# A change to a kernel

A Trainium2 kernel in raw Bass. Each change is traced through the code before it is run; then its result is given, and at the end why.

## The inputs

From the reference program:

~~~python
D_MODEL = 1024
BATCH = 1
SEQ = 256
DEPTH = 1
GRID_W = 64
CTX_LEN = 256
N_MIXERS = 2
N_HEADS = 16
HEAD_DIM = D_MODEL // N_HEADS
NA_MAX_ROWS = 8
NA_COLS = 16
POOL_SIZES = (2, 4, 8, 16)
N_POOL_GROUPS = len(POOL_SIZES)
POOL_GROUP_DIM = D_MODEL // N_POOL_GROUPS
N_EXPERTS = 32
TOP_K = 4
D_EXPERT = D_MODEL
SWIGLU_LIMIT = 7.0
SWIGLU_ALPHA = 1.702
RMS_EPS = 1e-6
N_ATTN_LAYERS = (DEPTH + N_MIXERS - 1) // N_MIXERS
N_POOL_LAYERS = DEPTH // N_MIXERS
kernel_name = 'hybrid_natten_pool_moe_dit'
_drawn_inputs = setup_inputs
def setup_inputs(seed: int = 0) -> dict:
    key = jax.random.key(seed)
    ks = jax.random.split(key, 20)
    f32 = jnp.float32
    D = D_MODEL
    nrm = lambda k, shape, s: jax.random.normal(k, shape, f32) * s
    return {
        'x': nrm(ks[0], (BATCH, SEQ, D), 1.0),
        'c': nrm(ks[1], (BATCH, D), 1.0),
        'ctx': nrm(ks[2], (BATCH, CTX_LEN, D), 1.0),
        'c_ctx': nrm(ks[3], (D,), 1.0),
        'ada_w': nrm(ks[4], (DEPTH, D, 6 * D), 0.5 * D ** -0.5),
        'ada_b': nrm(ks[5], (DEPTH, 6 * D), 0.02),
        'norm_g': 1.0 + nrm(ks[6], (DEPTH, 4, D), 0.05),
        'na_w_qkv': nrm(ks[7], (N_ATTN_LAYERS, D, 3 * D), D ** -0.5),
        'na_w_o': nrm(ks[8], (N_ATTN_LAYERS, D, D), D ** -0.5),
        'na_rpb': nrm(ks[9], (N_ATTN_LAYERS, N_HEADS, 2 * NA_MAX_ROWS - 1, 2 * NA_COLS - 1), 0.1),
        'pool_w': nrm(ks[10], (N_POOL_LAYERS, N_POOL_GROUPS, POOL_GROUP_DIM, POOL_GROUP_DIM), POOL_GROUP_DIM ** -0.5),
        'pool_b': nrm(ks[11], (N_POOL_LAYERS, N_POOL_GROUPS, POOL_GROUP_DIM), 0.02),
        'pool_scale': 1.0 + nrm(ks[12], (N_POOL_LAYERS, D), 0.1),
        'moe_w_router': nrm(ks[13], (DEPTH, D, N_EXPERTS), D ** -0.5),
        'moe_b_router': nrm(ks[14], (DEPTH, N_EXPERTS), 0.01),
        'moe_w_up': nrm(ks[15], (DEPTH, N_EXPERTS, D, 2 * D_EXPERT), D ** -0.5),
        'moe_b_up': nrm(ks[16], (DEPTH, N_EXPERTS, 2 * D_EXPERT), 0.02),
        'moe_w_down': nrm(ks[17], (DEPTH, N_EXPERTS, D_EXPERT, D), D_EXPERT ** -0.5),
        'moe_b_down': nrm(ks[18], (DEPTH, N_EXPERTS, D), 0.02),
    }
def setup_inputs(seed=0):
    import zlib
    import numpy as np
    out = dict(_drawn_inputs(seed))
    spreads = {}
    factors = {'na_rpb': 4.332, 'moe_b_up': 8.0, 'moe_b_down': 8.0, 'moe_b_router': 2.778}
    for name, (base, spread) in spreads.items():
        noise = np.random.default_rng([zlib.crc32(name.encode()), seed]).standard_normal(out[name].shape)
        drawn = base * np.exp(spread * noise) if base else spread * noise
        out[name] = __import__('jax').numpy.asarray(drawn.astype(out[name].dtype))
    for name, factor in factors.items():
        out[name] = (out[name] * factor).astype(out[name].dtype)
    return out
~~~

## The kernel

This version passes the check below. Parts that the changes do not touch are left out, as marked.

~~~python
from contextlib import ExitStack
import concourse.bass as bass
import numpy as np
from concourse import mybir
from concourse.alu_op_type import AluOpType as ALU
F32 = mybir.dt.float32
F32R = mybir.dt.float32r
BF16 = mybir.dt.bfloat16
I32 = mybir.dt.int32
ACT = mybir.ActivationFunctionType
AX = mybir.AxisListType
P = 128
D = 1024
TOK = 256
CTX = 256
KC = D // P
HEADS, HD = 16, 64
# ... lines 18 to 27 left out
HALF = 512
RING = 12
ADA0, QK, VV, ADA1, ADA2, WO, EXP = 0, 8, 16, 20, 28, 36, 40
PER, UPS = 6, 4
BIAS_SLOTS, BIAS_ROWS = 10, 6
def build(nc, x, c, ctx_in, c_ctx, ada_w, ada_b, norm_g, w_qkv, w_o, rpb, w_router, b_router,
          w_up, b_up, w_down, b_down, out):
    with ExitStack() as st:
# ... lines 36 to 40 left out
        def sem(name):
            return st.enter_context(nc.semaphore(name))
        pair = [st.enter_context(nc.psum_tensor(f"pair{i}", [P, 2, HALF], F32)) for i in range(4)]
        bank = [pair[i // 2][:, i % 2, :] for i in range(8)]
# ... lines 45 to 60 left out
        qT = q_mem[:, :].rearrange("p (k t) -> p k t", k=KC)
        h2 = q_mem[:, :].rearrange("p (t d) -> p t d", t=2)
        v_round = also("v_round", [P, 4 * D])
        v_mem = sb("v_mem", [P, 4 * D])
        v = v_mem[:, :].rearrange("p (t d) -> p t d", t=4)
        xT = v_mem[:, 0:512].rearrange("p (j s) -> p j s", j=4)
        glu = v_mem[:, 512:1024]
        lin = v_mem[:, 1024:1536]
        sig = v_mem[:, 1536:2048]
        act = v_mem[:, 2048:2560]
        aT = v_mem[:, 2560:3072].rearrange("p (j s) -> p j s", j=4)
        y_high, y_low = v_round[:, 3072:3584], hT_low_mem[:, 512:1024]
        combT = v_round[:, 3584:3840].rearrange("p (t s) -> p t s", t=2)
        comb_gates = v_mem[:, 3840:4096]
        wr2 = v_mem[:, 3072:3328].rearrange("p (k e) -> p k e", k=KC)
        wr_shift = v_mem[:, 3328:3584].rearrange("p (k e) -> p k e", k=KC)
# ... lines 77 to 82 stand in the diff
        for i in range(4):
            mod_high.append(also(f"mod_high{i}", [P, D]))
            mod.append(sb(f"mod{i}", [P, D]))
# ... lines 86 to 89 left out
        gain_high = also("gain_high", [P, D])
        gain = sb("gain", [P, D])
        adab = sb("adab", [P, 3, HALF])
# ... lines 93 to 103 left out
        ident = sb("ident", [P, P])
        ones = sb("ones", [P, P])
        before = sb("before", [P, P])
# ... lines 107 to 112 left out
        condT = sb("condT", [P, KC, 32])
        gcol = sb("gcol", [P, 2 * KC])
        ada_rows = sb("ada_rows", [2 * KC, P])
        scol, hcol = sb("scol", [P, 4, 2, 2]), sb("hcol", [P, 4, 2, 2])
# ... lines 117 to 143 left out
        slot_in = [sem(f"slot_in{i}") for i in range(RING)]
        expert_in = [sem(f"expert_in{j}") for j in range(PER)]
        ring_free = sem("ring_free")
        split_step, x_split, ctx_high, ctx_split = sem("split_step"), sem("x_split"), sem("ctx_high"), sem("ctx_split")
# ... lines 148 to 153 stand in the diff
        in_bias = [sem(f"in_bias{i}") for i in range(BIAS_SLOTS)]
        pool_step = sem("pool_step")
        consts = sem("consts")
        dve_step = sem("dve_step")
        adab_zero = sem("adab_zero")
        c_sig, c_silu, c_T, cond_ready = sem("c_sig"), sem("c_silu"), sem("c_T"), sem("cond_ready")
        rows_ready, bc_done = sem("rows_ready"), sem("bc_done")
        bc_dve, bc_act = sem("bc_dve"), sem("bc_act")
        ssq_ready, ms_ready, rstd_ready = sem("ssq_ready"), sem("ms_ready"), sem("rstd_ready")
        mod_ready, tr_done, tr_act = sem("mod_ready"), sem("tr_done"), sem("tr_act")
        proj_done, proj_act, proj_dve = sem("proj_done"), sem("proj_act"), sem("proj_dve")
# ... lines 165 to 184 left out
        aT_low, aT_high, aT_dve, aT_act = sem("aT_low"), sem("aT_high"), sem("aT_dve"), sem("aT_act")
        y_ready, y_split, slot_gates = sem("y_ready"), sem("y_split"), sem("slot_gates")
# ... lines 187 to 193 stand in the diff
            s = (EXP + 2 * j) % RING
            return ring[:, s:s + 2, :].rearrange("p s n -> p (s n)")
        def proj_here(eng, i):
            if i % 8 == 7:
                eng.wait_ge(split_used, i + 1)
            else:
                eng.wait_ge(proj_done, i + 1 - i // 8)
        def step_columns(s):
            what, k = s // KC, s % KC
            if what < 2:
                return (QK + k) % RING, slice(D * what, D * what + D)
# ... lines 205 to 207 left out
        def by_row(t):
            return t.rearrange("p (r c) -> p r c", c=GRID_W)
        def backwards(t):
            return by_row(t)[:, :, ::-1]
        def wchunk(n):
            return ring[:, n % RING, :]
        def wpair(n, i):
            return ring[:, (n + i // 2) % RING, D * (i % 2):D * (i % 2) + D]
        def load_bias(eng, h):
            s = h % BIAS_SLOTS
            for half in range(2):
                first = (h * RPB_ROWS + 5 - half) * RPB_COLS + 15 - (GRID_W - 1)
                src = bass.AP(rpb.tensor, first, [[1, GRID_W], [RPB_COLS, BIAS_ROWS], [1, GRID_W]])
                dst = bias[64 * half:64 * half + 64, s, :]
                eng.dma_start(dst.rearrange("p (i c) -> p i c", i=BIAS_ROWS), src).then_inc(in_bias[s], 16)
        def number_of_blocks(eng):
# ... lines 224 to 230 stand in the diff
        BC_AT = [1, 3, 5, 7]
        ADA2_AT = 10
        block = st.enter_context(nc.Block())
        @block.sync
        def _(sp):
            ada_k = ada_w[0].rearrange("(k p) n -> k p n", p=P)
# ... lines 237 to 245 stand in the diff
                    return v_2k[n - VV, :, :, 2048:3072]
                if n < ADA2:
                    return ada_k[n - ADA1, :, 2048:4096]
                if n < WO:
                    return ada_k[n - ADA2, :, 4096:6144]
                return wo_2k[n - WO, :, :, :]
            def load(n):
                if n >= RING:
                    sp.wait_ge(ring_free, n - RING + 1)
                src = source(n)
                dst = wchunk(n)
                if len(src.shape) == 3:
                    dst = dst.rearrange("p (k n) -> p k n", k=2)
# ... lines 259 to 267 stand in the diff
                load_bias(sp, h)
            for n in range(ADA1, WO):
                load(n)
            for h in range(BIAS_SLOTS, HEADS):
                sp.wait_ge(bias_used, 2 * ((h - BIAS_SLOTS) // 2 + 1))
                load_bias(sp, h)
# ... lines 274 to 277 left out
            def load_expert(e, j):
                src = (up_2k[bass.ds(e, 1), j] if j < UPS else down_4k[bass.ds(e, 1), j - UPS])
                sp.dma_start(expert_chunk(j), src.rearrange("a p n -> (a p) n")).then_inc(expert_in[j], 16)
            def expert(e, blocks_before):
                for j in range(PER):
                    sp.wait_ge(ring_free, blocks_before * PER + (EXP - PER + j + 1))
                    load_expert(e, j)
            for j in range(PER):
                sp.wait_ge(ring_free, EXP - RING + 2 * j + 2)
                load_expert(0, j)
            sp.wait_ge(tables_ready, 1)
# ... lines 289 to 291 left out
            for t in range(2):
                for i in range(2):
                    h = slice(HALF * i, HALF * i + HALF)
                    sp.wait_ge(fin_ready, 2 * t + (i + 1))
                    sp.dma_start(out[0][P * t:P * t + P, h], tmp[:, t, h]).then_inc(out_done, 16)
            sp.wait_ge(out_done, 64)
        @block.gpsimd
        def _(pool):
# ... lines 300 to 302 left out
            g.memset(ident[:, :], 0.0).then_inc(pool_step, 1)
# ... lines 304 to 315 left out
            g.affine_select(out=ident[:, :], in_=ident[:, :], compare_op=ALU.not_equal, fill=1.0, base=0,
# ... lines 317 to 319 left out
            def powers(k, cols):
                pool.wait_ge(ms_ready, k + 1)
# ... lines 322 to 332 stand in the diff
                       allow_small_or_imprecise_dtypes=True).then_inc(pool_step, 1)
            pool.wait_ge(pool_step, 4)
# ... lines 335 to 337 left out
            g.tensor_scalar(qcol[:, :], qcol[:, :], -float(WIN // 2), 0.0, ALU.add, ALU.max).then_inc(pool_step, 1)
            pool.wait_ge(pool_step, 6)
            g.tensor_scalar(qcol[:, :], qcol[:, :], float(GRID_W - WIN), 0.0, ALU.min, ALU.add).then_inc(pool_step, 1)
# ... lines 341 to 343 left out
            g.tensor_scalar(wtmp[:, 0, :], wmask[:, :], 0.0, NEG, ALU.is_lt, ALU.mult).then_inc(pool_step, 1)
            g.tensor_scalar(wtmp[:, 1, :], wmask[:, :], float(WIN - 1), NEG, ALU.is_gt, ALU.mult).then_inc(pool_step, 1)
# ... lines 346 to 351 stand in the diff
                                h_high[j][:, :, TOK:2 * TOK], ALU.subtract).then_inc(ctx_split, 1)
            def gain_row(i):
# ... lines 354 to 357 left out
                pool.dma_start(gain[:, :], norm_g[0][i:i + 1, :].to_broadcast([P, D])).then_inc(in_gain, 16)
            def mask_bias(h):
# ... lines 360 to 362 left out
                g.tensor_tensor(rows8, rows8, wmask[:, :].unsqueeze(1).to_broadcast([P, BIAS_ROWS, GRID_W]),
                                ALU.add).then_inc(bias_ready, 1)
# ... lines 365 to 367 left out
            for m in range(DUOS):
                pool.wait_ge(sum_inv, m + 1)
                for j in range(2):
                    pr = probs[2 * (m % 2) + j]
                    g.tensor_scalar(pr, pr, rinv[:, m % 2, j:j + 1], 1.0, ALU.mult, ALU.mult).then_inc(prob_ready, 1)
# ... lines 373 to 377 left out
            for k in range(2, 6):
                powers(k, 1)
            powers(6, 1)
            powers(7, 1)
        @block.scalar
        def _(sc):
            s = nc.scalar
            sc.dma_start(crow[0:KC, :], c.rearrange("a (k p) -> (a k) p", p=P)).then_inc(in_c, 16)
            sc.dma_start(crow[KC:2 * KC, :], c_ctx.rearrange("(k p) -> k p", p=P)).then_inc(in_c, 16)
# ... lines 387 to 394 stand in the diff
            sc.wait_ge(cond_ready, 1)
# ... lines 396 to 421 stand in the diff
                    s.activation(v[:, (i - 16) // 2, 0:HALF], bank[i % 8][:, :], ACT.Copy).then_inc(proj_act, 1)
            def take_shift2(i):
                sc.wait_ge(bc_done, 2 + i + 1)
                s.activation(shift2[:, HALF * i:HALF * i + HALF], bank[7][:, :], ACT.Copy).then_inc(bc_act, 1)
# ... lines 426 to 432 left out
            def take_probsT(m):
                sc.wait_ge(pT_done, m + 1)
                if m >= 2:
                    sc.wait_ge(o_done, m - 1)
                a = 2 * (m % 2)
# ... lines 438 to 444 stand in the diff
                    sc.dma_start(ada_rows[k:k + 4, :], adab[row:row + 1, g, :].rearrange("a (m p) -> a m p", p=P)).then_inc(in_rows, 16)
            for m in range(DUOS):
# ... lines 447 to 459 left out
            def take_x1T(t, half):
                i = 2 * t + half
                sc.wait_ge(x1T_done, i + 1)
                s.activation(x1T[:, 4 * half:4 * half + 4, P * t:P * t + P], bank[i][:, :].rearrange("p (k t) -> p k t", k=4),
                             ACT.Copy).then_inc(x1T_ready, 1)
            def take_part_logit(t):
                sc.wait_ge(part_logit_done, t + 1)
                s.activation(part_logit[:, t, :], bank[4 + 2 * t][:, 0:P], ACT.Copy).then_inc(part_logit_ready, 1)
# ... lines 468 to 472 left out
            for t in range(2):
                if t == 1:
                    sc.wait_ge(ssq_ready, 7)
                for i in range(2):
                    if (t, i) != (1, 1):
                        sc.wait_ge(wo_done, 2 * t + i + 1)
                    else:
                        sc.wait_ge(ring_free, EXP)
# ... lines 481 to 494 left out
            def take_xe(b):
                sc.wait_ge(gather_done, b + 1)
                s.activation(xe, bank[3][:, :], ACT.Copy).then_inc(xe_ready, 1)
            def take_xT(b):
                sc.wait_ge(xeT_done, b + 1)
                s.activation(xT, bank[3][:, :].rearrange("p (j s) -> p j s", j=4), ACT.Copy).then_inc(xT_ready, 1)
            take_xe(0)
            sc.wait_ge(gT_done, 1)
            s.activation(gT, bank[7][0:E, 0:TOK], ACT.Copy).then_inc(gT_ready, 1)
            take_xT(0)
            sc.wait_ge(rT_done, 1)
            s.activation(rT, bank[7][0:E, 0:TOK], ACT.Copy).then_inc(rT_ready, 1)
            def block_step(b, is_first=False):
# ... lines 508 to 511 left out
                s.activation(comb_gates, bank[4][:, 0:TOK], ACT.Copy, accum_out=gate_slot[:, :]).then_inc(slot_gates, 1)
                sc.wait_ge(glu_ready, b + 1)
                s.activation(sig, glu, ACT.Sigmoid, scale=ALPHA).then_inc(sig_ready, 1)
                take_xe(b + 1)
                sc.wait_ge(aT_high, b + 1)
                s.activation(aT[:, 2:4, :], bank[4][:, 0:TOK].rearrange("p (j s) -> p j s", j=2),
                             ACT.Copy).then_inc(aT_act, 1)
                take_xT(b + 1)
                sc.wait_ge(ring_free, b * PER + (EXP + PER))
# ... lines 521 to 523 left out
                s.activation(y_high, bank[2][:, :], ACT.Copy, scale=gate_slot[:, 0:1]).then_inc(y_ready, 1)
# ... lines 525 to 534 left out
        def _(ve):
            d = nc.vector
            steps = [0]
            def step(ins):
                ins.then_inc(dve_step, 1)
# ... lines 540 to 545 stand in the diff
            ve.wait_ge(pool_step, 2)
            ve.wait_ge(consts, 9)
            d.tensor_scalar(sel[:, 0, :], ones[:, :], 1.0, pmod[:, 0:1], ALU.subtract, ALU.is_equal)
# ... lines 549 to 580 stand in the diff
                    d.tensor_scalar(h, h, scol[:, k % 4, k // 4, part:part + 1], hcol[:, k % 4, k // 4, part:part + 1],
                                    ALU.mult, ALU.add).then_inc(mod_dve, 1)
            def split_x(j):
                ve.wait_ge(mod_dve, j + 1)
                ve.wait_ge(mod_act, j + 1)
                h = hT[:, 2 * j:2 * j + 2, 0:TOK]
                step(d.tensor_copy(h_high[j][:, :, 0:TOK], h))
                d.tensor_tensor(hT_low[:, 2 * j:2 * j + 2, 0:TOK], h, h_high[j][:, :, 0:TOK], ALU.subtract).then_inc(x_split, 1)
            def high_ctx(j):
                ve.wait_ge(mod_dve, 4 + j + 1)
                ve.wait_ge(mod_act, 4 + j + 1)
                d.tensor_copy(h_high[j][:, :, TOK:2 * TOK], hT[:, 2 * j:2 * j + 2, TOK:2 * TOK]).then_inc(ctx_high, 1)
            def split_weights(s):
                if s < 8:
                    chunk_here(ve, QK + s)
                elif s >= 16 and s % 2 == 0:
                    chunk_here(ve, VV + (s - 16) // 2)
                if s >= 2:
                    ve.wait_ge(split_used, s - 1)
                slot, cols = step_columns(s)
                w = ring[:, slot, cols]
                step(d.tensor_copy(w_high[s % 2], w))
                d.tensor_tensor(ring_low[:, slot, cols], w, w_high[s % 2], ALU.subtract).then_inc(w_split, 1)
            def take_projections(what):
# ... lines 605 to 630 stand in the diff
                for k in range(1, KC):
                    split_weights(8 * what + k)
            take_projections(2)
            def make_gate1(i):
                ve.wait_ge(in_gain, 16)
                ve.wait_ge(bc_done, i + 1)
                h = slice(HALF * i, HALF * i + HALF)
                d.tensor_tensor(gate1[:, h], bank[7][:, :], gain[:, h], ALU.mult).then_inc(bc_dve, 1)
            def scores(m):
# ... lines 640 to 644 left out
                d.tensor_tensor(sl, sl, bias[:, b0:b0 + 2, 2 * GRID_W * (1 - t):2 * GRID_W * (1 - t) + 256], ALU.add).then_inc(bias_used, 1)
# ... lines 646 to 654 left out
            def take_o(p):
                ve.wait_ge(o_done, 2 * p + 2)
                d.tensor_copy(by_row(oT[:, p, :]), backwards(bank[6][:, 0:TOK])).then_inc(o_ready, 1)
# ... lines 658 to 672 left out
            def scale_router():
# ... lines 674 to 677 left out
                d.tensor_tensor(wr2, wr[:, :, :], scale2_col.unsqueeze(2).to_broadcast([P, KC, E]), ALU.mult).then_inc(wr_ready, 1)
                step(d.tensor_tensor(wr_shift, wr[:, :, :], shift2_col.unsqueeze(2).to_broadcast([P, KC, E]), ALU.mult))
                d.tensor_scalar(ident4, slot_no[:, 0, 0:E], pmod[:, 0:1], 1.0, ALU.subtract, ALU.is_equal)
                d.tensor_reduce(wr_sum, wr_shift.rearrange("p k e -> p e k"), AX.X, ALU.add).then_inc(wr_ready, 1)
            scale_router()
            ve.wait_ge(in_gain, 32)
            for i in range(2):
                ve.wait_ge(bc_done, 4 + i + 1)
                h = slice(HALF * i, HALF * i + HALF)
                d.scalar_tensor_tensor(scale2[:, h], bank[i][:, :], 1.0, gain[:, h], ALU.add, ALU.mult).then_inc(bc_dve, 1)
# ... lines 688 to 695 left out
            for i in range(2):
                ve.wait_ge(bc_done, 6 + i + 1)
                h = slice(HALF * i, HALF * i + HALF)
                d.tensor_tensor(gate2[:, h], bank[2 + i][:, :], gain[:, h], ALU.mult).then_inc(bc_dve, 1)
            logit, top, rest, gate_e, mask = (small[:, 2 * i:2 * i + 2, :] for i in (0, 1, 3, 4, 5))
            def choose(t):
# ... lines 702 to 706 left out
                d.tensor_scalar(nmax[:, 0, t:t + 1], top[:, t, 0:1], -1.0, None, ALU.mult).then_inc(exp_gate_in, 1)
# ... lines 708 to 712 left out
            for t in range(2):
                for i in range(2):
                    ve.wait_ge(ssq_ready, 5 + 3 * t + i)
                    h = slice(HALF * i, HALF * i + HALF)
                    d.tensor_tensor(tmp[:, t, h], bank[4 + 2 * t + i][:, :], gate1[:, h], ALU.mult).then_inc(mx_used, 1)
# ... lines 718 to 720 left out
                if t == 1:
                    ve.wait_ge(logit0_done, 1)
                    d.tensor_tensor(logit0, bank[3][:, 0:E], br[:, :], ALU.add).then_inc(logit0_ready, 1)
                ve.wait_ge(rstd_ready, 3 + 2 * t)
                d.scalar_tensor_tensor(x1[:, t, :], tmp[:, t, :], rstd[:, 2 + 2 * t, 0:1], x1[:, t, :],
                                       ALU.mult, ALU.add).then_inc(x1_ready, 1)
# ... lines 727 to 749 left out
            def make_bsel(b):
                d.tensor_copy(bsel, owner3[:, bass.ds(b, 1)].to_broadcast([3 * E, SLOTS])).then_inc(bsel_ready, 1)
            make_pick(rank_e, 0)
            for t in range(2):
# ... lines 754 to 758 left out
                d.tensor_scalar(gate_e2[:, t, :], gate_e[:, t, :], top[:, t, 11:12], None, ALU.mult).then_inc(gates_ready, 1)
# ... lines 760 to 764 left out
            d.tensor_scalar(blocks[:, 2:3], blocks[:, 3:4], float(3 * SLOTS), blocks[:, 1:2], ALU.is_gt, ALU.add).then_inc(blocks_ready, 1)
# ... lines 766 to 772 left out
            d.scalar_tensor_tensor(base, place, -float(SLOTS), owner, ALU.mult, ALU.mult).then_inc(owner_ready, 1)
# ... lines 774 to 784 left out
            def add_part(t, b, is_first=False, banks=(6, 7)):
                ve.wait_ge(part_done, b * 4 + (2 * t + 2))
                for n in range(2):
                    dst = acc[:, t, HALF * n:HALF * n + HALF]
                    if is_first:
                        d.tensor_copy(dst, bank[banks[n]][:, :]).then_inc(acc_done, 1)
                    else:
                        d.tensor_tensor(dst, dst, bank[banks[n]][:, :], ALU.add).then_inc(acc_done, 1)
            def block_step(b, is_first=False):
# ... lines 794 to 805 left out
                d.tensor_tensor(glu, glu, sig, ALU.mult).then_inc(pre_ready, 1)
                ve.wait_ge(ring_free, b * PER + (EXP + UPS))
# ... lines 808 to 810 left out
                d.scalar_tensor_tensor(act, lin, 1.0, glu, ALU.add, ALU.mult).then_inc(act_ready, 1)
                ve.wait_ge(aT_low, b + 1)
                d.tensor_copy(aT[:, 0:2, :], bank[5][:, 0:TOK].rearrange("p (j s) -> p j s", j=2)).then_inc(aT_dve, 1)
# ... lines 814 to 816 left out
                d.scalar_tensor_tensor(y_low, bank[2][:, :], gate_slot[:, 0:1], y_high, ALU.mult, ALU.subtract).then_inc(y_split, 1)
# ... lines 818 to 822 left out
            def gate_rows(t):
                ve.wait_ge(acc_done, last_block * 4 + (2 * t + 2))
                d.tensor_tensor(tmp[:, t, :], acc[:, t, :], gate2[:, :], ALU.mult).then_inc(gated, 1)
# ... lines 826 to 828 left out
            def finish(t):
                ve.wait_ge(gated, t + 1)
                ve.wait_ge(rstd_ready, 7 + t)
                for i in range(2):
                    h = slice(HALF * i, HALF * i + HALF)
                    d.scalar_tensor_tensor(tmp[:, t, h], tmp[:, t, h], rstd[:, 6 + t, 0:1], x1[:, t, h],
                                           ALU.mult, ALU.add).then_inc(fin_ready, 1)
# ... lines 836 to 842 left out
            finish(1)
        @block.tensor
# ... lines 845 to 850 stand in the diff
            tr(bank[1][:, 0:2 * KC], csig, ident[0:2 * KC, 0:2 * KC]).then_inc(c_T, 1)
            pe.wait_ge(cond_ready, 2)
            def idle_products(dst, count):
                for _ in range(count):
                    mm(dst[:, 0:P], ident[:, :], ident[:, :], start=True, stop=True)
# ... lines 856 to 863 stand in the diff
            def ada(g, b):
                for k in range(KC):
                    n = (ADA0, ADA1, ADA2)[g] + k
                    chunk_here(pe, n)
                    for j in range(4):
# ... lines 869 to 888 stand in the diff
                    pe.wait_ge(x_split, k // 2 + 1)
                elif what == 1:
                    pe.wait_ge(ctx_split, k // 2 + 1)
                slot, cols = step_columns(s)
                w_parts = ring_low[:, slot, cols], w_high[s % 2], w_high[s % 2]
# ... lines 894 to 910 stand in the diff
                        last.then_inc(split_used, 1)
                    elif k == KC - 1:
                        last.then_inc(proj_done, 1)
            def score(m):
# ... lines 915 to 917 left out
                for j in range(2):
                    p0 = HD * j
                    last = mm(pair[m % 2][:, j, :], qT[p0:p0 + HD, p, P * t:P * t + P], kT[p0:p0 + HD, p, :],
# ... lines 921 to 941 left out
            pe.wait_ge(proj_act, 12)
            pe.wait_ge(proj_dve, 12)
            score(0)
            score(1)
            ada(1, 7)
            for m in range(DUOS):
                if m == ADA2_AT:
                    pe.wait_ge(bc_act, 2)
                    ada(2, 7)
                if m >= 1:
                    transpose_probs(m - 1)
                if m + 2 < DUOS:
                    score(m + 2)
# ... lines 955 to 961 stand in the diff
                    else:
                        pe.wait_ge(bc_act, 1)
                    broadcast(1, BC1[i:i + 1], [7])
                if m >= 2:
                    mix(m - 2)
# ... lines 967 to 973 stand in the diff
            pe.wait_ge(o_ready, HEADS // 2)
            for t in range(2):
                for i in range(2):
                    for k in range(KC):
                        if t == 0 and i == 0 and k % 2 == 0:
                            chunk_here(pe, WO + k // 2)
                        if t == 1 and i == 1 and k == 0:
                            pe.wait_ge(wr_ready, 1)
                        last = mm(bank[4 + 2 * t + i][:, :], oT[:, k, P * t:P * t + P],
                                  wpair(WO, k)[:, HALF * i:HALF * i + HALF], start=k == 0, stop=k == KC - 1)
                        if t == 1 and i == 1 and k % 2 == 1:
                            last.then_inc(ring_free, 1)
# ... lines 986 to 989 left out
            mm(bank[3][:, 0:E], ones[:, :], wr_sum, start=True, stop=True).then_inc(logit0_done, 1)
            for t in range(2):
# ... lines 992 to 1012 left out
                mm(bank[5 + 2 * t][:, 0:E], part_logit[:, t, :], ident4, start=True, stop=True).then_inc(logit_done, 1)
# ... lines 1014 to 1019 left out
            mm(bank[0][:, E:2 * E], before[:, :], mask[:, 1, :], start=False, stop=True).then_inc(rank_done, 1)
# ... lines 1021 to 1050 left out
            mm(bank[6][0:E, 0:1], before[0:E, 0:E], blocks[:, 2:3], start=True, stop=True).then_inc(first_done, 1)
# ... lines 1052 to 1179 left out
~~~

## The check

Each version is built for the chip and then run in the instruction-level simulator with its race detector on. The run must end, and the outputs must be finite and agree with the reference within bounds. A version can fail by a data race, a semaphore race, a deadlock, NaN or inf, wrong values, a read of memory that it has not written, or a refusal by the build. The simulator fills memory that was never written with NaN and refuses most reads of bytes that still belong to an earlier tile.

## Change 1, to the kernel above

~~~diff
--- before.py
+++ after.py
@@ -77,6 +77,7 @@
         part_logit = v_mem[:, 3584:3840].rearrange("p (t s) -> p t s", t=2)
         logit0, wr_sum, ident4 = v_mem[:, 3872:3904], v_mem[:, 3904:3936], v_mem[:, 3968:4000]
         scale2_col, shift2_col = v_mem[:, 3936:3944], v_mem[:, 3944:3952]
+        no_rows = v_mem[:, 0:HALF]
         tmp = v_mem[:, 0:2048].rearrange("p (t d) -> p t d", t=2)
         junk = v_mem[:, 2048:3072]
         mod_high, mod = [], []
@@ -148,6 +149,7 @@
         w_split, split_used = sem("w_split"), sem("split_used")
         in_g0, gcol_ready, cols_ready = sem("in_g0"), sem("gcol_ready"), sem("cols_ready")
         rowsT_done, mod_dve, mod_act = sem("rowsT_done"), sem("mod_dve"), sem("mod_act")
+        in_first_b = sem("in_first_b")
         in_c, in_adab, in_x, in_ctx = sem("in_c"), sem("in_adab"), sem("in_x"), sem("in_ctx")
         in_router, in_gain, in_res = sem("in_router"), sem("in_gain"), sem("in_res")
         in_bdown, in_bup, out_done = sem("in_bdown"), sem("in_bup"), sem("out_done")
@@ -187,7 +189,7 @@
         part_done, acc_done = sem("part_done"), sem("acc_done")
         gated, fin_ready = sem("gated"), sem("fin_ready")
         def chunk_here(eng, n):
-            eng.wait_ge(slot_in[n % RING], 16 * (n // RING + 1))
+            eng.wait_ge(slot_in[n % RING], 16 * (n // RING + 1) + (16 if n % RING < QK else 0))
         def expert_chunk_here(eng, e, j):
             eng.wait_ge(expert_in[j], e * 16 + 16)
         def expert_chunk(j):
@@ -224,7 +226,11 @@
             eng.wait_ge(tables_ready, 1)
             return eng.value_load(ends_i[0:1, E - 1:E], min_val=E, max_val=E + MAX_EXTRA)
         LAST_BANKS = ((6, 7), (0, 1))
-        TR_BANK = [2 + i % 6 for i in range(8)]
+        TR_BANK = [2 + i % 2 for i in range(8)]
+        TR_FREE = [max(i - 1, 0) for i in range(8)]
+        EARLY = 2
+        def q_place(i):
+            return bank[4 + 2 * (i % 2) + i // 4][:, TOK * (i // 2 % 2):TOK * (i // 2 % 2) + TOK]
         BC1 = [(0, 0), (0, 1), (0, 2), (0, 3)]
         DUOS = HEADS
         MASK_AT = [5 + i for i in range(HEADS - BIAS_SLOTS)]
@@ -237,9 +243,14 @@
             qkv_k = w_qkv[0].rearrange("(k p) n -> k p n", p=P)
             v_2k = w_qkv[0].rearrange("(j k p) n -> j p k n", p=P, k=2)
             wo_2k = w_o[0].rearrange("(j k p) n -> j p k n", p=P, k=2)
+            ada_half = ada_w[0][:, 0:2048].rearrange("(j k p) (s h n) -> h j k s p n", p=P, k=2, s=2, h=2)
+            def load_ada0(n):
+                h, j = n // 4, n % 4
+                for k in range(2):
+                    dst = wchunk(n)[:, D * k:D * k + D].rearrange("p (s n) -> p s n", s=2)
+                    sp.dma_start(dst,
+                                 ada_half[h, j, k].rearrange("s p n -> p s n")).then_inc(slot_in[n % RING], 16)
             def source(n):
-                if n < QK:
-                    return ada_k[n - ADA0, :, 0:2048]
                 if n < VV:
                     return qkv_k[n - QK, :, 0:2048]
                 if n < ADA1:
@@ -259,9 +270,13 @@
                 sp.dma_start(dst, src).then_inc(slot_in[n % RING], 16)
             sp.dma_start(tokens[:, 0:2, :], token_rows(x)).then_inc(in_x, 16)
             for n in range(4):
+                load_ada0(n)
+            for n in range(QK, QK + EARLY):
                 load(n)
             sp.dma_start(tokens[:, 2:4, :], token_rows(ctx_in)).then_inc(in_ctx, 16)
-            for n in range(4, ADA1):
+            for n in range(4, QK):
+                load_ada0(n)
+            for n in range(QK + EARLY, ADA1):
                 load(n)
             sp.wait_ge(tr_done, 8)
             for h in range(BIAS_SLOTS):
@@ -322,11 +337,10 @@
                 g.tensor_tensor(rstd[:, k, 0:cols], ms[:, k, 0:cols], neghalf[:, 0:1].to_broadcast([P, cols]),
                                 ALU.pow).then_inc(rstd_ready, 1)
             powers(0, 2)
-            powers(1, 2)
             pool.dma_start(wr[:, :, :], w_router[0].rearrange("(k p) e -> p k e", p=P)).then_inc(in_router, 16)
             pool.dma_start(br[:, :], b_router[0:1, :].to_broadcast([P, E])).then_inc(in_router, 16)
             pool.wait_ge(consts, 9)
-            pool.wait_ge(rstd_ready, 2)
+            pool.wait_ge(rstd_ready, 1)
             for j in range(2):
                 pool.wait_ge(pool_step, 2 + j)
                 g.iota(qcol[64 * j:64 * j + 64, :], [[0, 1]], base=GRID_W - 1, channel_multiplier=-1,
@@ -346,6 +360,7 @@
             pool.wait_ge(pool_step, 10)
             g.tensor_tensor(wmask[:, :], wtmp[:, 0, :], wtmp[:, 1, :], ALU.add).then_inc(pool_step, 1)
             pool.wait_ge(pool_step, 11)
+            powers(1, 2)
             for j in range(4):
                 pool.wait_ge(ctx_high, j + 1)
                 g.tensor_tensor(hT_low[:, 2 * j:2 * j + 2, TOK:2 * TOK], hT[:, 2 * j:2 * j + 2, TOK:2 * TOK],
@@ -387,8 +402,11 @@
             sc.dma_start(grow[0:KC, :], norm_g[0][0:1, :].rearrange("a (k p) -> (a k) p", p=P)).then_inc(in_g0, 16)
             sc.dma_start(grow[KC:2 * KC, :], norm_g[0][2:3, :].rearrange("a (k p) -> (a k) p", p=P)).then_inc(in_g0, 16)
             sc.wait_ge(adab_zero, 1)
-            for r in range(2):
-                sc.dma_start(adab[r:r + 97:32, :, :], ada_b[0].rearrange("(g j n) -> j g n", g=3, j=4)).then_inc(in_adab, 16)
+            first_b = ada_b[0][0:2048].rearrange("(s h n) -> h s n", s=2, h=2)
+            for h in range(2):
+                for r in range(2):
+                    row = 64 * h + r
+                    sc.dma_start(adab[row:row + 33:32, 0, :], first_b[h]).then_inc(in_first_b, 16)
             sc.wait_ge(in_c, 32)
             s.activation(csig, crow, ACT.Sigmoid).then_inc(c_sig, 1)
             sc.wait_ge(c_T, 1)
@@ -396,26 +414,42 @@
             s.activation(gcol[:, :], bank[1][:, 2 * KC:4 * KC], ACT.Copy).then_inc(gcol_ready, 1)
             s.activation(condT[:, :, 0:2], bank[1][:, 0:2 * KC].rearrange("p (r k) -> p k r", r=2),
                          ACT.Copy).then_inc(cond_ready, 1)
-            for t in range(4):
+            def square_tokens(t):
                 sc.wait_ge(in_x if t < 2 else in_ctx, 16)
                 s.activation(kT_mem[:, D * t:D * t + D], tokens[:, t, :], ACT.Square,
                              accum_out=ssq[:, t:t + 1]).then_inc(ssq_ready, 1)
-            for i in range(8):
+            def take_tokens(i):
                 sc.wait_ge(tr_done, i + 1)
                 t, k0 = i // 2, 4 * (i % 2)
                 s.activation(hT[:, k0:k0 + 4, P * t:P * t + P], bank[TR_BANK[i]][:, :].rearrange("p (k t) -> p k t", k=4),
                              ACT.Copy).then_inc(tr_act, 1)
-            sc.wait_ge(cols_ready, 4)
-            sc.wait_ge(tr_act, 8)
-            for part in range(2):
-                for k in range(1, KC, 2):
+            def modulate_odd(part, chunks):
+                for k in chunks:
                     h = hT[:, k, TOK * part:TOK * part + TOK]
                     s.activation(h, h, ACT.Identity, bias=hcol[:, k % 4, k // 4, part:part + 1],
                                  scale=scol[:, k % 4, k // 4, part:part + 1]).then_inc(mod_act, 1)
+            square_tokens(0)
+            square_tokens(1)
+            for r in range(2):
+                sc.dma_start(adab[r:r + 97:32, 1:3, :],
+                             ada_b[0][2048:6144].rearrange("(g j n) -> j g n", g=2, j=4)).then_inc(in_adab, 16)
+            for i in range(4):
+                take_tokens(i)
+            sc.wait_ge(cols_ready, 2)
+            sc.wait_ge(tr_act, 4)
+            modulate_odd(0, (1, 3))
+            square_tokens(2)
+            square_tokens(3)
+            for i in range(4, 8):
+                take_tokens(i)
+            sc.wait_ge(cols_ready, 4)
+            sc.wait_ge(tr_act, 8)
+            modulate_odd(0, (5, 7))
+            modulate_odd(1, (1, 3, 5, 7))
             for i in range(0, 24, 2):
                 proj_here(sc, i)
                 if i < 8:
-                    s.activation(by_row(qT[:, i, :]), backwards(bank[i % 8][:, 0:TOK]), ACT.Copy, scale=HD ** -0.5).then_inc(proj_act, 1)
+                    s.activation(by_row(qT[:, i, :]), backwards(q_place(i)), ACT.Copy, scale=HD ** -0.5).then_inc(proj_act, 1)
                 elif i < 16:
                     s.activation(kT[:, i - 8, :], bank[i % 8][:, :], ACT.Copy).then_inc(proj_act, 1)
                 else:
@@ -438,7 +472,7 @@
                 s.activation(probsT[:, a:a + 2, :, :].rearrange("p u k t -> p (u k t)"),
                              pair[2][:, :, :].rearrange("p u c -> p (u c)"), ACT.Copy).then_inc(pT_ready, 1)
             def turn_rows(g, first_row):
-                sc.wait_ge(rows_ready, g + 1)
+                sc.wait_ge(rows_ready, g + 2)
                 for j in range(2):
                     row = first_row + 32 * j
                     k = KC * (g - 1) + 4 * j
@@ -540,6 +574,7 @@
                 steps[0] += 1
                 ve.wait_ge(dve_step, steps[0])
             d.memset(adab[:, :, :], 0.0).then_inc(adab_zero, 1)
+            d.memset(no_rows, 0.0).then_inc(adab_zero, 1)
             d.memset(condT[:, :, :], 0.0).then_inc(cond_ready, 1)
             ve.wait_ge(c_sig, 1)
             d.tensor_tensor(csig, csig, crow, ALU.mult).then_inc(c_silu, 1)
@@ -549,32 +584,34 @@
             step(d.tensor_scalar(sel[:, 1, :], ones[:, :], pmod[:, 0:1], None, ALU.is_equal))
             def mean_squares(k, src, cols):
                 d.tensor_scalar(ms[:, k, 0:cols], src, 1.0 / D, EPS, ALU.mult, ALU.add).then_inc(ms_ready, 1)
-            for part in range(2):
+            def scale_tokens(part):
                 ve.wait_ge(ssq_ready, 2 * part + 2)
                 mean_squares(part, ssq[:, 2 * part:2 * part + 2], 2)
                 ve.wait_ge(rstd_ready, part + 1)
                 for t in range(2 * part, 2 * part + 2):
                     d.tensor_scalar(tokens[:, t, :], tokens[:, t, :], rstd[:, part, t % 2:t % 2 + 1], None,
                                     ALU.mult).then_inc(mod_ready, 1)
+            def take_first_rows(h):
+                ve.wait_ge(ring_free, ADA0 + 4 * h + 4)
+                ve.wait_ge(in_first_b, 64)
+                rows = adab[64 * h:64 * h + 64, 0, :]
+                d.tensor_tensor(rows, bank[0][64 * h:64 * h + 64, :], rows, ALU.add).then_inc(rows_ready, 1)
+            def take_columns(h):
+                ve.wait_ge(gcol_ready, 1)
+                ve.wait_ge(rowsT_done, h + 1)
+                cols = bank[1][:, :].rearrange("p (m j s) -> p m j s", m=4, j=4)
+                gains = gcol[:, 0:KC].rearrange("p (j m) -> p m j", m=4)
+                d.scalar_tensor_tensor(scol[:, :, h, :], cols[:, :, 2 * h + 1, 0:2], 1.0,
+                                       gains[:, :, h].unsqueeze(2).to_broadcast([P, 4, 2]), ALU.add,
+                                       ALU.mult).then_inc(cols_ready, 1)
+                d.tensor_copy(hcol[:, :, h, :], cols[:, :, 2 * h, 0:2]).then_inc(cols_ready, 1)
+                ve.wait_ge(cols_ready, 2 * h + 2)
             def take_rows(g):
                 ve.wait_ge(ring_free, (ADA0, ADA1, ADA2)[g] + KC)
-                if g == 0:
-                    ve.wait_ge(in_adab, 32)
-                else:
-                    ve.wait_ge(rowsT_done if g == 1 else bc_done, (1, 4)[g - 1])
-                b = (0, 7, 7)[g]
+                ve.wait_ge(in_adab, 32)
+                ve.wait_ge(rowsT_done if g == 1 else bc_done, (2, 4)[g - 1])
                 rows = adab[:, g, :]
-                d.tensor_tensor(rows, bank[b][:, :], rows, ALU.add).then_inc(rows_ready, 1)
-            take_rows(0)
-            ve.wait_ge(gcol_ready, 1)
-            ve.wait_ge(rowsT_done, 1)
-            cols = bank[1][:, :].rearrange("p (m j s) -> p m j s", m=4, j=4)
-            gains = gcol[:, 0:KC].rearrange("p (j m) -> p m j", m=4)
-            for part in range(2):
-                d.scalar_tensor_tensor(scol[:, :, :, part], cols[:, :, 2:4, part], 1.0, gains, ALU.add, ALU.mult).then_inc(cols_ready, 1)
-                d.tensor_copy(hcol[:, :, :, part], cols[:, :, 0:2, part]).then_inc(cols_ready, 1)
-            ve.wait_ge(cols_ready, 4)
-            ve.wait_ge(tr_act, 8)
+                d.tensor_tensor(rows, bank[7][:, :], rows, ALU.add).then_inc(rows_ready, 1)
             def modulate_even(part, chunks=range(0, KC, 2)):
                 for k in chunks:
                     h = hT[:, k, TOK * part:TOK * part + TOK]
@@ -605,26 +642,34 @@
                 for i in range(8 * what + 1, 8 * what + 8, 2):
                     proj_here(ve, i)
                     if what == 0:
-                        d.tensor_scalar(by_row(qT[:, i, :]), backwards(bank[i % 8][:, 0:TOK]), HD ** -0.5, None, ALU.mult).then_inc(proj_dve, 1)
+                        d.tensor_scalar(by_row(qT[:, i, :]), backwards(q_place(i)), HD ** -0.5, None, ALU.mult).then_inc(proj_dve, 1)
                     elif what == 1:
                         d.tensor_copy(kT[:, i - 8, :], bank[i % 8][:, :]).then_inc(proj_dve, 1)
                     else:
                         d.tensor_copy(v[:, (i - 16) // 2, HALF:D], bank[i % 8][:, :]).then_inc(proj_dve, 1)
+            scale_tokens(0)
+            take_first_rows(0)
+            take_columns(0)
+            ve.wait_ge(tr_act, 4)
             modulate_even(0, (0, 2))
             split_x(0)
             ve.wait_ge(pool_step, 11)
             split_weights(0)
             split_x(1)
             split_weights(1)
+            scale_tokens(1)
+            take_first_rows(1)
+            take_columns(1)
+            split_weights(2)
             modulate_even(0, (4, 6))
+            split_weights(3)
             split_x(2)
             split_x(3)
-            split_weights(2)
+            ve.wait_ge(tr_act, 8)
             modulate_even(1)
-            split_weights(3)
             for j in range(4):
+                split_weights(4 + j)
                 high_ctx(j)
-                split_weights(4 + j)
             for what in range(1, 3):
                 split_weights(8 * what)
                 take_projections(what - 1)
@@ -845,6 +890,9 @@
         def _(pe):
             mm, tr = nc.tensor.matmul, nc.tensor.transpose
             pe.wait_ge(consts, 9)
+            pe.wait_ge(adab_zero, 2)
+            for b in range(4, 8):
+                mm(bank[b][:, :], ident[:, :], no_rows, start=True, stop=False)
             pe.wait_ge(c_silu, 1)
             pe.wait_ge(in_g0, 32)
             tr(bank[1][:, 2 * KC:4 * KC], grow, ident[0:2 * KC, 0:2 * KC])
@@ -856,8 +904,8 @@
             def transpose_tokens(i):
                 t, k0 = i // 2, 4 * (i % 2)
                 pe.wait_ge(mod_ready, t + 1)
-                if i >= 6:
-                    pe.wait_ge(tr_act, i - 5)
+                if TR_FREE[i] > 0:
+                    pe.wait_ge(tr_act, TR_FREE[i])
                 for j in range(4):
                     last = tr(bank[TR_BANK[i]][:, P * j:P * j + P], tokens[:, t, P * (k0 + j):P * (k0 + j) + P], ident[:, :])
                 last.then_inc(tr_done, 1)
@@ -869,20 +917,37 @@
                         last = mm(bank[b][32 * j:32 * j + 32, :], condT[:, k, :], wchunk(n)[:, HALF * j:HALF * j + HALF],
                                   start=k == 0, stop=k == KC - 1)
                     last.then_inc(ring_free, 1)
-                    if g == 0:
-                        for i in {3: (0, 1), 4: (2, 3), 6: (4, 5), 7: (6, 7)}.get(k, ()):
-                            transpose_tokens(i)
+            def first_ada(h):
+                for n in range(4 * h, 4 * h + 4):
+                    chunk_here(pe, n)
+                    for k in range(2):
+                        for i in range(2):
+                            row, col = 64 * h + 32 * i, D * k + HALF * i
+                            last = mm(bank[0][row:row + 32, :], condT[:, 2 * (n % 4) + k, :], wchunk(n)[:, col:col + HALF],
+                                      start=n % 4 == 0 and k == 0, stop=n % 4 == 3 and k == 1)
+                    last.then_inc(ring_free, 1)
+                    if n % 4 in (1, 2):
+                        i = 4 * h + 2 * (n % 4) - 2
+                        transpose_tokens(i)
+                        transpose_tokens(i + 1)
+            def turn_first_rows(h):
+                pe.wait_ge(rows_ready, h + 1)
+                if h == 1:
+                    pe.wait_ge(cols_ready, 2)
+                r = slice(64 * h, 64 * h + 64)
+                for m in range(4):
+                    last = tr(bank[1][:, P * m + 64 * h:P * m + 64 * h + 64], adab[r, 0, P * m:P * m + P], ident[r, r])
+                last.then_inc(rowsT_done, 1)
             def broadcast(g, jobs, banks):
                 for (r, j), b in zip(jobs, banks):
                     mm(bank[b][:, :], sel[32 * j:32 * j + 32, r, :], adab[32 * j:32 * j + 32, g, :],
                        start=True, stop=True).then_inc(bc_done, 1)
-            ada(0, 0)
-            pe.wait_ge(rows_ready, 1)
-            for m in range(4):
-                last = tr(bank[1][:, P * m:P * m + P], adab[:, 0, P * m:P * m + P], ident[:, :])
-            last.then_inc(rowsT_done, 1)
-            idle_products(bank[0], 16)
+            first_ada(0)
+            turn_first_rows(0)
             for s in range(24):
+                if s == EARLY:
+                    first_ada(1)
+                    turn_first_rows(1)
                 what, k = s // KC, s % KC
                 pe.wait_ge(w_split, s + 1)
                 if what == 0:
@@ -894,17 +959,23 @@
                 h_parts = h_high[k // 2][:, k % 2, :], h_high[k // 2][:, k % 2, :], hT_low[:, k, :]
                 for i in range(8):
                     n = 8 * what + i
-                    if what > 0 and k == 0:
+                    if what == 1 and k == 0 and i == 0:
+                        pe.wait_ge(cols_ready, 4)
+                        pe.wait_ge(tr_act, 8)
+                    if what == 1 and k == 0 and i >= 4:
+                        pe.wait_ge(proj_act if i < 6 else proj_dve, 2 + 2 * (i % 2))
+                    if what == 2 and k == 0:
                         pe.wait_ge(proj_act if n % 2 == 0 else proj_dve, (n - 8) // 2 + 1)
                     for part, (w, h) in enumerate(zip(w_parts, h_parts)):
                         if what < 2:
                             cols = TOK * (what + 1)
-                            out_, left, right = bank[i][:, 0:cols], w[:, P * i:P * i + P], h[:, 0:cols]
+                            out_ = q_place(i) if what == 0 else bank[i][:, :]
+                            left, right = w[:, P * i:P * i + P], h[:, 0:cols]
                         else:
                             t, j = i // 2, i % 2
                             out_, left, right = bank[i][:, :], h[:, P * t:P * t + P], w[:, HALF * j:HALF * j + HALF]
                         last = mm(out_, left, right,
-                                  start=k == 0 and part == 0, stop=k == KC - 1 and part == 2)
+                                  start=what > 0 and k == 0 and part == 0, stop=k == KC - 1 and part == 2)
                         if part == 0 and i == 7 and (what == 1 or (what == 2 and k % 2 == 1)):
                             last.then_inc(ring_free, 1)
                     if i == 7:
@@ -955,7 +1026,7 @@
                 if m in BC_AT:
                     i = BC_AT.index(m)
                     if i == 0:
-                        pe.wait_ge(rows_ready, 2)
+                        pe.wait_ge(rows_ready, 3)
                         pe.wait_ge(dve_step, 1)
                     elif i < 3:
                         pe.wait_ge(bc_dve, i)
@@ -967,7 +1038,7 @@
             transpose_probs(DUOS - 1)
             mix(DUOS - 2)
             mix(DUOS - 1)
-            pe.wait_ge(rows_ready, 3)
+            pe.wait_ge(rows_ready, 4)
             broadcast(2, BC1, range(4))
             pe.wait_ge(in_rows, 64)
             tr(bank[7][:, 0:2 * KC], ada_rows[:, :], ident[0:2 * KC, 0:2 * KC]).then_inc(colsT_done, 1)
~~~

### Trace

1. The hunks, in order:
 - `no_rows` names `v_mem[:, 0:HALF]`.
 - `in_first_b` is a new semaphore.
 - `chunk_here` adds 16 for slots 0 to 7.
 - `TR_BANK` becomes banks 2 and 3, and `TR_FREE`, `EARLY` and `q_place` (banks 4 to 7) are new.
 - `load_ada0` issues two DMAs per chunk, and the load order changes.
 - `powers(1, 2)` moves behind `pool_step` 11.
 - The bias load splits into `first_b` and the later g=1,2 part.
 - ACT interleaves squares, token copies and odd modulation, and its q reads use `q_place`.
 - `turn_rows` waits for g+2.
 - DVE clears `no_rows`, and its row and column work is cut into halves.
 - PE clears banks 4 to 7, then runs `first_ada` and `turn_first_rows`. Its q products use `start=False`.
 - The later `rows_ready` waits rise by one.

2. Does `chunk_here` count right? Chunk 0 gets two increments of 16, and the wait is 16+16=32. Chunk 12 (slot 0) waits 16*2+16=48, which is 32+16. Chunk 24 waits 64. Chunk 8 (slot 8) waits 16. Load 12 waits `ring_free` 1 and load 19 waits 8. `first_ada(0)` gives 1 to 4 and `first_ada(1)` gives 5 to 8. The totals agree.

3. Is the ada layout consistent? `ada_half[h, j, k]` holds rows (2j+k)*128+p and columns s*1024+h*512+n. It lands at `D*k + HALF*s`. `first_ada` reads `condT[:, 2 * (n % 4) + k, :]` and column `D*k+HALF*i`, and writes quadrant 2h+i. The bias DMA for h=1, r=1 writes rows 65 and 97, column blocks s=0,1, into the same quadrants. `take_columns` takes the scale from j=2h+1 and the shift from j=2h. Feature chunk 4h+m matches `scol[:, k % 4, k // 4, ...]`. The shapes are all [P,4,2]. Values hold.

4. Are the bias reads guarded? Four DMAs give 64 on `in_first_b`, and `ve.wait_ge(in_first_b, 64)` waits for all of them. `adab` is cleared before the DMAs by `adab_zero` 1. The g=1,2 part gives 32 on `in_adab`, waited in `take_rows`. Closed.

5. Can the halves deadlock?
 - DVE `scale_tokens(0)` needs `ssq_ready` 2 and `rstd_ready` 1; both precede any later wait.
 - PE transposes 0 to 3 inside `first_ada(0)`. Transpose 2 needs `tr_act` 1 and transpose 3 needs 2, which ACT gives.
 - `take_first_rows(0)` needs `ring_free` 4, and `turn_first_rows(0)` needs `rows_ready` 1.
 - `split_x(1)` needs `mod_act` 2, from `modulate_odd(0, (1, 3))`.
 - PE runs s=0,1 and then `first_ada(1)`. Its transposes 4 to 7 need `mod_ready` 3 and 4, which DVE gives from `scale_tokens(1)` after `rstd_ready` 2. Pool reaches `powers(1, 2)` without needing a ctx step.
 - `split_weights(2)` needs `split_used` 1. `split_x(2)` needs `mod_act` 3, given after `cols_ready` 4. `high_ctx(3)` needs `mod_act` 8.
 
 No cycle appears.

6. Are banks 0 to 3 reused safely? The second half of bank 0 is quadrants 2 and 3, away from DVE's read of quadrants 0 and 1. `turn_first_rows(1)` waits `cols_ready` 2, so DVE is out of bank 1. K products wait `cols_ready` 4 and `tr_act` 8. Closed.

7. Is the clearing sound? `pe.wait_ge(adab_zero, 2)` follows the `no_rows` memset, and `ident` is covered by `consts`. A start matmul over 128 partitions and 512 columns writes zero and sets the bits, so the later `start=False` products add onto zero. The Trainium skill's PSUM page states this accumulate-where-set rule. Token transposes now stay in banks 2 and 3, and the other transposes before the q products end write bank 1, so nothing clears the bits in between. The left-out lines decide whether other names share `v_mem[:, 0:512]` or the token memory; no verdict rests on them.

8. Where do the eight q results lie? i=0: bank 4, columns 0:256. i=1: bank 6, 0:256. i=2: bank 4, 256:512. i=3: bank 6, 256:512. i=4 and 6 share bank 5; i=5 and 7 share bank 7. None overlap in bytes, and ACT's banks (4, 5) differ from DVE's (6, 7).

9. Can an engine read a q bank while PE still writes it? At s=7, k=7, PE runs i=0 with `last.then_inc(proj_done, 1)`, then three products for i=1 into bank 6, then i=2 into bank 4. ACT runs `proj_here(sc, 0)`, which is `eng.wait_ge(proj_done, 0 + 1 - 0)`, and at once reads `backwards(q_place(0))` from bank 4. PE has no wait between i=0 and i=2: the only waits inside the i loop are for `what` 1 and 2. So ACT's read of bank 4, all four quadrants, is unordered with PE's write of bank 4 columns 256:512.

10. Does a later case match? ACT's i=4 waits for `proj_done` 5 and reads bank 5, while PE's i=6 still writes bank 5. DVE's i=1 waits for `proj_done` 2 and reads bank 6, while i=3 may still be writing it. i=5 against i=7 is the same in bank 7. Before the change each i had its own bank, so the same waits were enough. The Trainium skill's PSUM page says that two engines in one bank and quadrant collide even at disjoint columns, with an error and wrong data, and asks for semaphores by bank.

11. Do the K-phase waits help? `proj_act` 2 before i=4, 4 before i=5, and `proj_dve` 2 and 4 before i=6 and 7 cover all reads of banks 4 to 7. They guard the next phase only, not the s=7 writes.

12. Remaining counts: `rows_ready` reaches 2 from the halves, 3 from g=1 and 4 from g=2. The waits 3 and 4 and g+2 agree.

13. Weighing: values, counts and progress hold. The open fault is step 9, where no wait orders ACT in bank 4 with PE's next q block there. The likely first failure is this bank conflict. The doubt is whether the detector judges PSUM by bank or only by bytes.

Verdict before the run: it fails with a data race (chance of passing: 36 in 100).

### Result

The version failed with a data race.

~~~text
PsumBankConflict: PSUM bank conflict (core 0): Activation READ(pair2) and the earlier PE WRITE(pair2) both use PSUM bank 4, partitions 0-31, and nothing orders them: the earlier instruction is PE instruction #253 and engine Activation is only synchronized with PE instructions through #249.
Prior Instruction I-1685 :  PE Matmult out=[dt.float32@pair2_set+256:[[1024, 128], [1, 256]]] in=[dt.float32r@mod_high3_set+512:[[1024, 128], [1, 256]], dt.float32r@ring_low_set+6400:[[24576, 128], [1, 128]]] start_tensor_calc=False stop_tensor_calc=False tile_size=(128, 128) tile_position=(0, 0) 
Current Instruction I-473 : ACT Activation wait:S[proj_done]>=1 out=[dt.float32@q_mem_set:[[2048, 128], [1, 256]]] in=[dt.float32@pair2_set+63:[[1024, 128], [64, 4], [-1, 64]], 0, 0.125, 0] func=ActivationFunctionType.Copy  update:S[proj_act]++1
~~~

## Why change 1 failed

Another version passed the same check. Against the failing version:

~~~diff
--- before.py
+++ after.py
@@ -447,7 +447,7 @@
             modulate_odd(0, (5, 7))
             modulate_odd(1, (1, 3, 5, 7))
             for i in range(0, 24, 2):
-                proj_here(sc, i)
+                proj_here(sc, i if i >= KC else i | 2)
                 if i < 8:
                     s.activation(by_row(qT[:, i, :]), backwards(q_place(i)), ACT.Copy, scale=HD ** -0.5).then_inc(proj_act, 1)
                 elif i < 16:
@@ -640,7 +640,7 @@
                 d.tensor_tensor(ring_low[:, slot, cols], w, w_high[s % 2], ALU.subtract).then_inc(w_split, 1)
             def take_projections(what):
                 for i in range(8 * what + 1, 8 * what + 8, 2):
-                    proj_here(ve, i)
+                    proj_here(ve, i if i >= KC else i | 2)
                     if what == 0:
                         d.tensor_scalar(by_row(qT[:, i, :]), backwards(q_place(i)), HD ** -0.5, None, ALU.mult).then_inc(proj_dve, 1)
                     elif what == 1:
@@ -975,7 +975,8 @@
                             t, j = i // 2, i % 2
                             out_, left, right = bank[i][:, :], h[:, P * t:P * t + P], w[:, HALF * j:HALF * j + HALF]
                         last = mm(out_, left, right,
-                                  start=what > 0 and k == 0 and part == 0, stop=k == KC - 1 and part == 2)
+                                  start=what > 0 and k == 0 and part == 0,
+                                  stop=k == KC - 1 and part == 2 and (what > 0 or i % 4 >= 2))
                         if part == 0 and i == 7 and (what == 1 or (what == 2 and k % 2 == 1)):
                             last.then_inc(ring_free, 1)
                     if i == 7:
~~~

`q_place` packs two q results into one bank: i=0 and i=2 share bank 4, i=1 and i=3 bank 6, i=4 and i=6 bank 5, i=5 and i=7 bank 7. The waits still count single results. At s=7 the matmul that ends i=0 raises `proj_done` to 1, and ACT's `proj_here(sc, 0)` lets it read `q_place(0)`. PE goes on with i=1 and then i=2, which writes `pair2` at +256, the upper half of bank 4. The message names that pair: PE #253, I-1685, against I-473 with `S[proj_done]>=1`, synchronized only through #249. #249 is the last product of i=0; three for i=1 follow, and #253 is the first of i=2.

The repair waits with `i | 2`: ACT's i=0 waits for 3 and i=4 for 7, DVE's i=1 for 4 and i=5 for 8 on `split_used`, so both halves of a bank are complete before a read. That cures it. The `stop=` hunk lets only the second result of a bank carry stop; the message does not involve it.

The deciding rule stands in the message and on that page: two engines in one bank and quadrant collide even at disjoint columns, with an error and wrong reads. A chip would be exposed whenever the accesses overlap in time (not run).

The trace in hindsight. The forecast was right. Step 9 decided it: `proj_done` 1 releases ACT while PE still has i=2 to write in bank 4, with three products for i=1 between, as #249 and #253 confirm. Step 10's further pairs follow the same pattern and are not run; the passing version moves their waits too. In step 5, `split_x(2)` needs `mod_act` 3, which ACT gives after `cols_ready` 4, and `high_ctx(3)` needs 8. The result settles the doubt in step 13: the detector judges PSUM by bank and quadrant, since the two accesses share no bytes. Step 7 is false where it leaves to the left-out lines whether other names share `v_mem[:, 0:512]`: the printed lines already place `v`, `xT` and `tmp` there. The failure does not turn on it.

To carry over. When results that had a PSUM bank each are packed two to a bank in the same quadrants, check that the reader of the first waits for the last write of the second, or that the writes of the second wait for that read, even where their columns are disjoint.
